# Sample-state outer products and the prompt-state stores: work order on PE and GpSimd, and the queue that issues the final-state stores

A Trainium2 kernel in raw Bass, reviewed for correctness before it was run.

## The reference

~~~python
import math
import jax, jax.numpy as jnp
from jax import lax
import numpy as np
D_MODEL = 1024
BATCH = 1
SEQ = 256
DEPTH = 2
DEC_BATCH = 8
DEC_SEQ = 4
PAST_LEN = 2048
PAGE_SIZE = 128
A_WIDTH = D_MODEL
A_GROUPS = 8
A_GROUP_DIM = A_WIDTH // A_GROUPS
A_CHUNK = 128
R_HEADS = 4
R_QK_DIM = D_MODEL // R_HEADS
R_V_DIM = 2 * R_QK_DIM
R_QK_WIDTH = R_HEADS * R_QK_DIM
R_V_WIDTH = R_HEADS * R_V_DIM
R_CHUNK = 128
ROPE_BASE = 10000.0
IN_COLS = 2 * A_WIDTH + 2 * R_QK_WIDTH + 2 * R_V_WIDTH + 2 * D_MODEL
N_GROUPS = 4
EXPERTS_PER_GROUP = 8
N_EXPERTS = N_GROUPS * EXPERTS_PER_GROUP
TOP_K = 2
EXPERT_DIM = 256
EPS = 1e-6
kernel_name = "hybrid_gmlp_retention_hmoe_decode_step"
def rmsnorm(x, g):
    xf = x.astype(jnp.float32)
    y = xf * lax.rsqrt(jnp.mean(xf * xf, axis=-1, keepdims=True) + EPS)
    return (y * g.astype(jnp.float32)).astype(x.dtype)
def layernorm(x, g, b):
    xf = x.astype(jnp.float32)
    mu = jnp.mean(xf, axis=-1, keepdims=True)
    var = jnp.mean(jnp.square(xf - mu), axis=-1, keepdims=True)
    y = (xf - mu) * lax.rsqrt(var + EPS) * g.astype(jnp.float32) + b.astype(jnp.float32)
    return y.astype(x.dtype)
def head_groupnorm(y):
    mu = jnp.mean(y, axis=-1, keepdims=True)
    var = jnp.mean(jnp.square(y - mu), axis=-1, keepdims=True)
    return (y - mu) * lax.rsqrt(var + EPS)
def rotary(x, pos):
    half = x.shape[-1] // 2
    inv_freq = jnp.power(ROPE_BASE, -jnp.arange(half, dtype=jnp.float32) / half)
    ang = pos.astype(jnp.float32)[:, None] * inv_freq[None, :]
    cos = jnp.cos(ang)[None, :, None, :]
    sin = jnp.sin(ang)[None, :, None, :]
    xf = x.astype(jnp.float32)
    x1, x2 = xf[..., :half], xf[..., half:]
    return jnp.concatenate([x1 * cos - x2 * sin, x1 * sin + x2 * cos], axis=-1)
def chunk_spatial_gating(u, v, w_s, b_s):
    B, T, _ = v.shape
    t_pad = -(-T // A_CHUNK) * A_CHUNK
    vp = jnp.pad(v, ((0, 0), (0, t_pad - T), (0, 0)))
    n = t_pad // A_CHUNK
    vg = vp.reshape(B, n, A_CHUNK, A_GROUPS, A_GROUP_DIM)
    causal = jnp.tril(jnp.ones((A_CHUNK, A_CHUNK), dtype=bool))
    ws = jnp.where(causal[None], w_s, jnp.zeros_like(w_s))
    mixed = jnp.einsum("gts,bnsgc->bntgc", ws, vg) + b_s.T[None, None, :, :, None]
    mixed = mixed.reshape(B, t_pad, A_WIDTH)[:, :T]
    return u * mixed
def retention(q, k, v, r0, chunk):
    B, T, H, dk = q.shape
    dv = v.shape[-1]
    n = T // chunk
    log_g = jnp.log1p(-jnp.power(2.0, -5.0 - jnp.arange(H, dtype=jnp.float32)))
    idx = jnp.arange(chunk, dtype=jnp.float32)
    diff = idx[:, None] - idx[None, :]
    decay_mask = jnp.where(diff >= 0, jnp.exp(log_g[:, None, None] * jnp.maximum(diff, 0.0)), 0.0)
    xi = jnp.exp(log_g[:, None] * (idx + 1.0))
    zeta = jnp.exp(log_g[:, None] * (chunk - 1.0 - idx))
    chunk_decay = jnp.exp(log_g * chunk)
    def to_chunks(a):
        return a.astype(jnp.float32).reshape(B, n, chunk, H, a.shape[-1]).transpose(1, 0, 3, 2, 4)
    qc, kc, vc = to_chunks(q), to_chunks(k), to_chunks(v)
    def step(r, inp):
        qi, ki, vi = inp
        scores = jnp.einsum("bhtd,bhsd->bhts", qi, ki) * decay_mask[None]
        inner = jnp.einsum("bhts,bhse->bhte", scores, vi)
        cross = jnp.einsum("bhtd,bhde->bhte", qi, r) * xi[None, :, :, None]
        r_new = r * chunk_decay[None, :, None, None] + jnp.einsum("bhsd,bhse->bhde", ki * zeta[None, :, :, None], vi)
        return r_new, inner + cross
    r_final, out = lax.scan(step, r0.astype(jnp.float32), (qc, kc, vc))
    out = out.transpose(1, 0, 3, 2, 4).reshape(B, T, H, dv)
    return out, r_final
def token_mixing(h, pos, r0, p, l):
    B, T, _ = h.shape
    z = h @ p["w_in"][l]
    sizes = [A_WIDTH, A_WIDTH, R_QK_WIDTH, R_QK_WIDTH, R_V_WIDTH, R_V_WIDTH, D_MODEL, D_MODEL]
    u, v, q, k, vr, gr, ga, gb = jnp.split(z, np.cumsum(sizes)[:-1].tolist(), axis=-1)
    u = jax.nn.gelu(u)
    v = layernorm(jax.nn.gelu(v), p["ln_v_g"][l], p["ln_v_b"][l])
    a = chunk_spatial_gating(u, v, p["w_s"][l], p["b_s"][l])
    q = rotary(q.reshape(B, T, R_HEADS, R_QK_DIM), pos)
    k = rotary(k.reshape(B, T, R_HEADS, R_QK_DIM), pos) * (R_QK_DIM ** -0.5)
    vr = vr.reshape(B, T, R_HEADS, R_V_DIM)
    chunk = R_CHUNK if T % R_CHUNK == 0 else T
    y, r_new = retention(q, k, vr, r0, chunk)
    y = head_groupnorm(y).reshape(B, T, R_V_WIDTH).astype(h.dtype)
    b = jax.nn.silu(gr) * y
    merged = jax.nn.sigmoid(ga) * (a @ p["w_a_out"][l]) + jax.nn.sigmoid(gb) * (b @ p["w_b_out"][l])
    return merged @ p["w_o"][l], r_new.astype(r0.dtype), v
def hier_moe(h, p, l):
    B, T, D = h.shape
    N = B * T
    x = h.reshape(N, D)
    g_logits = (x @ p["w_router_group"][l] + p["b_router_group"][l]).astype(jnp.float32)
    g_prob = jax.nn.softmax(g_logits, axis=-1)
    g_w, g_idx = lax.top_k(g_prob, 1)
    e_logits = (x @ p["w_router_expert"][l] + p["b_router_expert"][l]).astype(jnp.float32)
    e_logits = e_logits.reshape(N, N_GROUPS, EXPERTS_PER_GROUP)
    sel = jnp.broadcast_to(g_idx[:, :, None], (N, 1, EXPERTS_PER_GROUP))
    e_in = jnp.take_along_axis(e_logits, sel, axis=1)[:, 0]
    e_val, e_idx = lax.top_k(e_in, TOP_K)
    e_w = jax.nn.softmax(e_val, axis=-1) * g_w
    expert_id = g_idx * EXPERTS_PER_GROUP + e_idx
    combine = jnp.sum(jax.nn.one_hot(expert_id, N_EXPERTS, dtype=jnp.float32) * e_w[..., None], axis=1)
    gate = jnp.einsum("nd,edf->nef", x, p["w_gate"][l])
    up = jnp.einsum("nd,edf->nef", x, p["w_up"][l])
    hid = jax.nn.silu(gate) * up * combine[..., None].astype(x.dtype)
    out = jnp.einsum("nef,efd->nd", hid, p["w_down"][l])
    return out.reshape(B, T, D)
def run_trunk(x, c, pos, r_init, p):
    r_out, v_out = [], []
    silu_c = jax.nn.silu(c)
    for l in range(DEPTH):
        mod = silu_c @ p["w_mod"][l] + p["b_mod"][l]
        sh1, sc1, gt1, sh2, sc2, gt2 = jnp.split(mod[:, None, :], 6, axis=-1)
        h = rmsnorm(x, p["norm1_g"][l]) * (1.0 + sc1) + sh1
        if r_init is None:
            r0 = jnp.zeros((x.shape[0], R_HEADS, R_QK_DIM, R_V_DIM), jnp.float32)
        else:
            r0 = r_init[l]
        mix, r_new, v_rows = token_mixing(h, pos, r0, p, l)
        x = x + gt1 * mix
        h = rmsnorm(x, p["norm2_g"][l]) * (1.0 + sc2) + sh2
        x = x + gt2 * hier_moe(h, p, l)
        r_out.append(r_new)
        v_out.append(v_rows)
    return rmsnorm(x, p["final_g"]), jnp.stack(r_out), jnp.stack(v_out)
def setup_inputs(seed: int = 0) -> dict:
    key = jax.random.key(seed)
    ks = jax.random.split(key, 24)
    nrm = jax.random.normal
    D = D_MODEL
    f32 = jnp.float32
    return {
        "x_prompt": nrm(ks[0], (BATCH, SEQ, D), f32),
        "x_sample": nrm(ks[1], (DEC_BATCH, DEC_SEQ, D), f32),
        "state_ret": 0.05 * nrm(ks[2], (DEPTH, DEC_BATCH, R_HEADS, R_QK_DIM, R_V_DIM), f32),
        "c_prompt": nrm(ks[3], (BATCH, D), f32),
        "c_sample": nrm(ks[4], (DEC_BATCH, D), f32),
        "w_mod": 0.5 * D ** -0.5 * nrm(ks[5], (DEPTH, D, 6 * D), f32),
        "b_mod": 0.02 * nrm(ks[6], (DEPTH, 6 * D), f32),
        "norm1_g": 1.0 + 0.02 * nrm(ks[7], (DEPTH, D), f32),
        "w_in": D ** -0.5 * nrm(ks[8], (DEPTH, D, IN_COLS), f32),
        "ln_v_g": 1.0 + 0.02 * nrm(ks[9], (DEPTH, A_WIDTH), f32),
        "ln_v_b": 0.02 * nrm(ks[10], (DEPTH, A_WIDTH), f32),
        "w_s": A_CHUNK ** -0.5 * nrm(ks[11], (DEPTH, A_GROUPS, A_CHUNK, A_CHUNK), f32),
        "b_s": 1.0 + 0.02 * nrm(ks[12], (DEPTH, A_GROUPS, A_CHUNK), f32),
        "w_a_out": A_WIDTH ** -0.5 * nrm(ks[13], (DEPTH, A_WIDTH, D), f32),
        "w_b_out": R_V_WIDTH ** -0.5 * nrm(ks[14], (DEPTH, R_V_WIDTH, D), f32),
        "w_o": D ** -0.5 * nrm(ks[15], (DEPTH, D, D), f32),
        "norm2_g": 1.0 + 0.02 * nrm(ks[16], (DEPTH, D), f32),
        "w_router_group": D ** -0.5 * nrm(ks[17], (DEPTH, D, N_GROUPS), f32),
        "b_router_group": 0.01 * nrm(ks[18], (DEPTH, N_GROUPS), f32),
        "w_router_expert": D ** -0.5 * nrm(ks[19], (DEPTH, D, N_EXPERTS), f32),
        "b_router_expert": 0.01 * nrm(ks[20], (DEPTH, N_EXPERTS), f32),
        "w_gate": D ** -0.5 * nrm(ks[21], (DEPTH, N_EXPERTS, D, EXPERT_DIM), f32),
        "w_up": D ** -0.5 * nrm(ks[22], (DEPTH, N_EXPERTS, D, EXPERT_DIM), f32),
        "w_down": EXPERT_DIM ** -0.5 * nrm(ks[23], (DEPTH, N_EXPERTS, EXPERT_DIM, D), f32),
        "final_g": 1.0 + 0.02 * nrm(jax.random.fold_in(key, 99), (D,), f32),
    }
def reference(x_prompt, x_sample, state_ret, c_prompt, c_sample, w_mod, b_mod, norm1_g, w_in,
              ln_v_g, ln_v_b, w_s, b_s, w_a_out, w_b_out, w_o, norm2_g, w_router_group,
              b_router_group, w_router_expert, b_router_expert, w_gate, w_up, w_down, final_g):
    p = dict(w_mod=w_mod, b_mod=b_mod, norm1_g=norm1_g, w_in=w_in, ln_v_g=ln_v_g, ln_v_b=ln_v_b,
             w_s=w_s, b_s=b_s, w_a_out=w_a_out, w_b_out=w_b_out, w_o=w_o, norm2_g=norm2_g,
             w_router_group=w_router_group, b_router_group=b_router_group,
             w_router_expert=w_router_expert, b_router_expert=b_router_expert,
             w_gate=w_gate, w_up=w_up, w_down=w_down, final_g=final_g)
    pos_prompt = jnp.arange(x_prompt.shape[1], dtype=jnp.int32)
    pos_sample = PAST_LEN + jnp.arange(x_sample.shape[1], dtype=jnp.int32)
    y_prompt, state_ret_prompt, _ = run_trunk(x_prompt, c_prompt, pos_prompt, None, p)
    y_sample, state_ret_sample, state_chunk_v_sample = run_trunk(x_sample, c_sample, pos_sample, state_ret, p)
    return (y_prompt, y_sample, state_ret_prompt, state_ret_sample, state_chunk_v_sample)
_drawn_inputs = setup_inputs
def setup_inputs(seed=0):
    import zlib
    import numpy as np
    out = dict(_drawn_inputs(seed))
    spreads = {}
    factors = {'ln_v_g': 2.761,
     'ln_v_b': 2.86,
     'b_s': 7.474,
     'norm2_g': 3.329,
     'b_router_group': 8.0,
     'b_router_expert': 6.963,
     'final_g': 2.856}
    for name, (base, spread) in spreads.items():
        noise = np.random.default_rng([zlib.crc32(name.encode()), seed]).standard_normal(out[name].shape)
        drawn = base * np.exp(spread * noise) if base else spread * noise
        out[name] = __import__('jax').numpy.asarray(drawn.astype(out[name].dtype))
    for name, factor in factors.items():
        out[name] = (out[name] * factor).astype(out[name].dtype)
    return out
~~~

## The kernel before

This version passed the check below.

Parts that the change does not touch are left out, as marked.

~~~python
import math
from contextlib import ExitStack
import numpy as np
import concourse.bass as bass
from concourse import mybir
D = 1024
SEQ = 256
DEPTH = 2
NB, NT = 8, 4
NS = NB * NT
TOK = SEQ + NS
PAST = 2048
P = 128
KT = D // P
HEADS, DK, DV = 4, 256, 512
QKW, VW = HEADS * DK, HEADS * DV
GROUPS, PER_GROUP, FE = 4, 8, 256
NE = GROUPS * PER_GROUP
ROWS = 1 + NB
EPS = 1e-6
SLOT = 4096
RING = 4
CAP = 64
OCAP = 128
PACK = 2 * TOK
HEAD = TOK + CAP
TAIL = PACK - HEAD
HGW = PACK + OCAP
PAIRS = NE // 2
NOVER = (2 * TOK) // (CAP + 1)
MODS = 12
SLOT_STEPS = (
# ... lines 33 to 36 left out
SLOT_OF = {s: n for n, s in enumerate(SLOT_STEPS)}
TOKEN_SLOTS = len(SLOT_STEPS)
MOE_SLOTS = NE // 2 * 3
LAYER_SLOTS = TOKEN_SLOTS + MOE_SLOTS
AHEAD = 6
# ... lines 42 to 71 left out
STEPS = [layer_steps(l) for l in range(DEPTH)]
LAST_MODS = [[("mod", (1, i)) for i in range(4, AHEAD)], []]
GROUPS_OF_MODS = {
# ... lines 75 to 81 left out
FOLD_OF = {m: (l, name, n) for (l, name), group in GROUPS_OF_MODS.items() for n, m in enumerate(group)}
YBANK = 7
# ... lines 84 to 141 left out
LOADS, LAST_TILE = [], {}
# ... lines 143 to 159 left out
LOAD_AT = {key: n for n, key in enumerate(LOADS)}
assert len(LOADS) == DEPTH * LAYER_SLOTS
HALVED = [key[1][0] == "pair" for key in LOADS]
REST_TURN = [sum(HALVED[n % RING:n + 1:RING]) for n in range(len(LOADS))]
MOD_TURN = {m: n for n, m in enumerate(key[1][1] for key in LOADS if key[1][0] == "mod")}
# ... lines 165 to 178 left out
CONSTS = {}
# ... lines 180 to 190 left out
CW = _at
CFIRST = P + ROWS + 1
PFIRST = 6 * KT + 2 * KT
PARAMS = {}
# ... lines 195 to 201 left out
PW = _at
def decay(head):
    return math.log1p(-(2.0 ** (-5 - head)))
def constants():
# ... lines 206 to 219 left out
    pos = np.concatenate([np.arange(SEQ), np.tile(PAST + np.arange(NT), NB)]).astype(f)
# ... lines 221 to 252 left out
QK_AT = 0
MERGED_AT = QK_AT + 2 * KT * TOK
VV_AT = MERGED_AT + KT * TOK
SG_AT = VV_AT + 2 * VW + DV
WORK = SG_AT + 2 * VW + DV
TURNS = 6
SUM_BANKS = (6, 7, 2, 3, 4, 5)
VARS = 3 + 2 * HEADS + 1
LN_DONE = 3
B_DONE = 2 * HEADS + 1
NORMS = 2 * DEPTH
SAMPLES = slice(SEQ, TOK)
TTILES = ((0, P), (1, P), (2, NS))
def build(nc, stream, consts, params, x_in, c_in, gfin, y_out, state_out, state_sample_out, v_out):
    f32, i32 = mybir.dt.float32, mybir.dt.int32
    ALU, ACT, AX = mybir.AluOpType, mybir.ActivationFunctionType, mybir.AxisListType
    with ExitStack() as ctx:
        def sb(name, shape, dt=f32):
            return ctx.enter_context(nc.sbuf_tensor(name, shape, dt))
        def sem(name):
            return ctx.enter_context(nc.semaphore(name))
# ... lines 274 to 303 left out
        ps = [ctx.enter_context(nc.psum_tensor(f"ps{b}", [P, 512], f32)) for b in range(8)]
# ... lines 305 to 444 left out
        def norm_of(l, n):
            return 2 * l + n - 1
        def tiles(l, step, names):
            return [(l, step, name) for name in names]
        def mod_of(l):
            return mods[:, l, :, :]
        def row(ap, index):
            return ap[bass.ds(index, 1), :, :].rearrange("o p w -> (o p) w")
        block = ctx.enter_context(nc.Block())
        @block.sync
        def _(sp):
            def load(n):
                sp.dma_start(ring[n % RING][:, :], row(stream, row_of(LOADS[n]))).then_inc(slot_loaded[n % RING], 16)
            def load_half(n, half):
                cols = slice(half * SLOT // 2, (half + 1) * SLOT // 2)
                landed = rest_of_slot if half else slot_loaded
                sp.dma_start(ring[n % RING][:, cols], row(stream, row_of(LOADS[n]))[:, cols]).then_inc(landed[n % RING], 16)
            sp.dma_start(cT[:, :, :], c_in).then_inc(c_loaded, 16)
            sp.dma_start(xT[:, :, :], x_in).then_inc(x_loaded, 16)
            sp.dma_start(prm[:, 0:PFIRST], params[0, :, 0:PFIRST]).then_inc(head_loaded, 16)
            sp.dma_start(bias_next[:, :], params[1, :, 0:6 * KT]).then_inc(head_loaded, 16)
            sp.dma_start(cst[:, 0:CFIRST], consts[:, 0:CFIRST]).then_inc(head_loaded, 16)
            for n in range(RING):
                load(n)
            for n in range(RING, len(LOADS)):
                if n == RING + 1:
                    sp.dma_start(cst[:, CFIRST:CW], consts[:, CFIRST:CW]).then_inc(rest_loaded, 16)
                    sp.dma_start(gfs[:, :], gfin).then_inc(rest_loaded, 16)
                    sp.dma_start(prm[:, PFIRST:PW], params[0, :, PFIRST:PW]).then_inc(params_loaded[0], 16)
                before = LOADS[n - RING]
                if before in STATE_TURN:
                    sp.wait_ge(state_stored[n % RING], 16 * STATE_TURN[before])
                elif HALVED[n] and HALVED[n - RING] and before[1][2] < 2:
                    sp.wait_ge(half_read, before[0] * PAIRS + before[1][1] + 1)
                else:
                    wait_made(sp, LAST_TILE[before])
                if HALVED[n]:
                    load_half(n, 0)
                    if HALVED[n - RING] and before[1][2] < 2:
                        wait_made(sp, LAST_TILE[before])
                    load_half(n, 1)
                else:
                    load(n)
            for half in range(4):
                sp.wait_ge(y_ready, 2 * half + 2)
                sp.dma_start(y_out[:, 2 * half:2 * half + 2, :], hT[:, 2 * half:2 * half + 2, :]).then_inc(y_stored, 16)
            sp.wait_ge(y_stored, 64)
        @block.gpsimd
        def _(pool):
            pool.memset(ones[:, :], 1.0).then_inc(setup_done, 1)
            pool.memset(novf[:, :], 0.0).then_inc(setup_done, 1)
            pool.wait_ge(rest_loaded, 32)
            def inverse_root(l, n):
                pool.wait_ge(var_ready, l * VARS + n + 1)
                if n >= 5:
                    pool.wait_ge(b_ready, l * B_DONE + n - 4)
                m = n % 2
                pool.tensor_tensor(rstd[:, m:m + 1], moments[:, m, 1:2], C("eps"), ALU.add)
                pool.drain()
                pool.tensor_tensor(rstd[:, m:m + 1], rstd[:, m:m + 1], C("half"), ALU.pow).then_inc(rstd_ready, 1)
            for l in range(DEPTH):
                if l > 0:
                    pool.wait_ge(x_ready, (norm_of(l, 1) - 1) * KT + 1)
                    pool.dma_start(prm[:, PFIRST:PW], params[l, :, PFIRST:PW]).then_inc(params_loaded[l], 16)
                pool.wait_ge(params_loaded[l], 16)
                wss = cut(R("wss"), 2, NS)
# ... lines 511 to 513 left out
                pool.affine_select(out=wst, in_=wst, compare_op=ALU.is_ge, fill=0.0, base=0,
                                   pattern=[[0, 8], [1, P]], channel_multiplier=-1).then_inc(mask_ready, 1)
                n_var = 0
                for step in STEPS[l]:
                    kind, i = step
                    if step == ("v", 1):
                        inverse_root(l, 0)
                        inverse_root(l, 1)
                        n_var = 2
                    elif step == ("lnfold", 1):
                        inverse_root(l, n_var)
                        n_var += 1
                        pool.wait_ge(ln_ready, l * LN_DONE + LN_DONE)
                        pool.dma_start(row(v_out, l), work[:, VV_AT + 2 * D:VV_AT + 2 * D + 2 * P]).then_inc(v_stored, 16)
                        pool.memset(prm[:, ln_at:ln_at + 2 * D], 0.0).then_inc(qm_zero, 1)
                    elif kind == "st":
                        if i == 0:
                            wait_reads(pool, [(l, ("kts", 0), "t")])
                        if i >= 2:
                            wait_made(pool, (l, ("st", i - 2), f"1{HEADS - 1}"))
                        pool.tensor_tensor(kzm[:, i % 2, :], kzs[:, :], C("zetas")[:, i:i + 1].broadcast_to([P, DK]), ALU.mult).then_inc(kzm_ready, 1)
                    elif kind == "r1":
                        inverse_root(l, n_var)
                        n_var += 1
                    elif kind == "y":
                        inverse_root(l, n_var)
                        n_var += 1
                        wait_reads(pool, tiles(l, step, ("f0", "f1")))
                        pool.dma_start(row(state_out, l * HEADS + i), r1[:, i % 2, :, :].rearrange("p d e -> p (d e)")).then_inc(rf_stored, 16)
                    elif kind == "ysum":
                        inverse_root(l, n_var)
                        n_var += 1
                    elif kind == "o":
                        for f in range(max(1, 4 * i), min(4 * i + 4, KT - 1)):
                            pool.wait_ge(square_ready, norm_of(l, 2) * KT + f + 1)
                            if f > 1:
                                pool.drain()
                            pool.tensor_tensor(square[2][:, 0, :], square[2][:, 0, :], square[2][:, f, :], ALU.add).then_inc(sum_ready, 1)
                assert n_var == VARS
                pool.wait_ge(tables_ready, l + 1)
                if l + 1 < DEPTH:
                    pool.dma_start(prm[:, 0:PFIRST], params[l + 1, :, 0:PFIRST]).then_inc(head_next, 16)
                first = pool.value_load(novi[0:1, 0:1], min_val=0, max_val=DEPTH * NOVER)
                number = pool.value_load(novi[0:1, 1:2], min_val=0, max_val=NOVER)
                with pool.If(number > 0):
                    wait_made(pool, (l, ("pair", 0), f"g{KT // 2 - 1}"))
                    with pool.Fori(0, number) as n:
                        o = first + n
                        gu = pool.value_load(otab[0:1, 0, bass.ds(n, 1)], min_val=0, max_val=LAYER_SLOTS - 1)
                        dn = pool.value_load(otab[0:1, 1, bass.ds(n, 1)], min_val=0, max_val=LAYER_SLOTS - 1)
                        half = pool.value_load(otab[0:1, 2, bass.ds(n, 1)], min_val=0, max_val=1)
                        halves = stream.rearrange("s p (q w) -> s q p w", q=2)
                        pool.wait_ge(over_gu_made, o + 1)
                        pool.dma_start(ovw, row(stream, l * LAYER_SLOTS + gu)).then_inc(over_gu_loaded, 16)
                        pool.wait_ge(over_down_made, o + 1)
                        pool.dma_start(ovd[:, 0:2 * D], halves[bass.ds(l * LAYER_SLOTS + dn, 1), bass.ds(half, 1), :, :].rearrange("s q p w -> (s q p) w")).then_inc(over_down_loaded, 16)
            pool.wait_ge(v_stored, 16 * DEPTH)
            pool.wait_ge(rf_stored, 16 * HEADS * DEPTH)
            for r in range(RING):
                if _stores[r]:
                    pool.wait_ge(state_stored[r], 16 * _stores[r])
        @block.tensor
        def _(pe):
            pending = []
            def mm(out, lhsT, rhs, start, stop, **k):
                return nc.tensor.matmul(out, lhsT, rhs, start=start, stop=stop, **k)
            def transposed(out, in_, ident):
                return mm(out, in_, ident, True, True, is_transpose=True)
            def slot(l, key):
                n = LOAD_AT[l, key]
                pe.wait_ge(slot_loaded[n % RING], 16 * (n // RING + 1))
                return ring[n % RING]
            def wait_rest(l, key):
                n = LOAD_AT[l, key]
                pe.wait_ge(rest_of_slot[n % RING], 16 * REST_TURN[n])
            def ss(m, key, f):
# ... lines 590 to 602 left out
            def token_major(l, step):
                w = cut(slot(l, step)[:, :], KT, 512)
                m = norm_of(l, 1)
                for tt in range(2):
                    out = wait_free(pe, (l, step, f"p{tt}"))
                    for k in range(KT):
                        if step == ("v", 0) and tt == 0:
                            pe.wait_ge(affine_ready, m * KT + k + 1)
                        last = mm(out[:, :], hT[:, k, tt * P:tt * P + P], w[:, k, :], k == 0, k == KT - 1)
# ... lines 612 to 615 left out
                for k in range(KT):
                    for j in range(4):
                        last = mm(out[32 * j:32 * j + 32, 0:P], hT[:, k, SAMPLES], w[:, k, j * P:j * P + P],
                                  k == 0, k == KT - 1, skip_group_check=True)
                made(last, (l, step, "s"))
            def fold_pending(group=None):
                if not pending or group is not None and FOLD_OF[pending[0][1][1]][0:2] != group:
                    return
                l, step = pending.pop()
# ... lines 625 to 633 left out
            def mod_product(l, step):
                w = cut(slot(l, step)[:, :], KT, 512)
                out = wait_free(pe, (l, step, "modp"))
                for half in range(2):
                    for j in range(4):
                        last = mm(out[32 * j:32 * j + 32, :], cT[:, 2 * j + half, :], w[:, 2 * j + half, :],
                                  half == 0, half == 1, skip_group_check=True)
                made(last, (l, step, "modp"))
                fold_pending()
                pending.append((l, step))
            def gather(keys, four, cols, at):
                for k in range(4 * four, 4 * four + 4):
                    out = wait_free(pe, keys[k % 4]) if at == 0 else ps[bank(keys[k % 4])]
                    for tt in range(2):
                        mm(out[:, at:at + cols.stop - cols.start], htok[:, tt, k * P:k * P + P], psel[:, tt, cols], tt == 0, False, skip_group_check=True)
                for k in range(4 * four, 4 * four + 4):
                    rows = slice(32 * (k % 4), 32 * (k % 4) + 32)
                    out = ps[bank(keys[k % 4])][:, at:at + cols.stop - cols.start]
                    last = mm(out, htok[rows, 2, four * P:four * P + P], psel[rows, 2, cols], False, True, skip_group_check=True)
                    if at + 2 * (cols.stop - cols.start) > 512:
                        made(last, keys[k % 4])
# ... lines 655 to 662 left out
            for l in range(DEPTH):
                for step in STEPS[l]:
# ... lines 665 to 676 left out
                    elif step == ("rstd", 2):
                        out = wait_free(pe, (l, "ss2"))
                        pe.wait_ge(sum_ready, (l + 1) * (KT - 2))
                        mm(out[:, 0:TOK], ones[:, :], square[2][:, 0, :], True, False)
                        pe.wait_ge(square_ready, norm_of(l, 2) * KT + KT)
                        made(mm(out[:, 0:TOK], ones[:, :], square[2][:, KT - 1, :], False, True), (l, "ss2"))
                    elif kind in ("v", "vr", "gr"):
                        token_major(l, step)
                    elif kind in ("u", "ga", "q", "k", "gb"):
                        if l == 0 and step == ("u", 0):
                            pe.wait_ge(rest_loaded, 32)
                        feature_major(l, step, hT)
# ... lines 689 to 717 left out
                    elif kind == "kts":
                        out = wait_free(pe, (l, step, "t"), [(l, (m, s), f"c{c}") for m in "qk" for s in range(2) for c in range(4)])
                        for dt in range(2):
                            for h in range(HEADS):
                                last = mm(out[32 * h:32 * h + 32, dt * P:dt * P + P], kT[:, 2 * h + dt, SAMPLES], C("ident"),
                                          True, True, skip_group_check=True)
                        made(last, (l, step, "t"))
                    elif kind == "scs":
                        out = wait_free(pe, (l, step, "t"))
                        for dt in range(2):
                            for h in range(HEADS):
                                last = mm(out[32 * h:32 * h + 32, 0:NS], kT[:, 2 * h + dt, SAMPLES], qT[:, 2 * h + dt, SAMPLES],
                                          dt == 0, dt == 1, skip_group_check=True)
                        made(last, (l, step, "t"))
                    elif kind == "kt":
# ... lines 733 to 737 left out
                    elif kind == "sc":
# ... lines 739 to 743 left out
                        made(last, (l, step, "t"))
                    elif kind == "r1":
                        values = vr[:, 0, i * DV:i * DV + DV]
                        for dt in range(2):
# ... lines 748 to 752 left out
                    elif kind == "y":
                        values = vr[:, 1, i * DV:i * DV + DV]
                        out = wait_free(pe, (l, step, "y1"))
                        mm(out[:, :], scT[:, 1, :], values, True, False)
                        pe.wait_ge(qx_ready, l * HEADS + i + 1)
                        for dt in range(2):
                            wait_reads(pe, [(l, ("r1", i), f"r{dt}")])
                            last = mm(out[:, :], qx[:, dt, :], r1[:, i % 2, dt, :], False, dt == 1)
                        made(last, (l, step, "y1"))
                        for dt in range(2):
                            out = wait_free(pe, (l, step, f"f{dt}"))
                            made(mm(out[:, :], kz[:, 1, dt * P:dt * P + P], values, True, True), (l, step, f"f{dt}"))
                    elif kind == "st":
                        out = ps[YBANK]
                        if i == 0:
                            wait_free(pe, (l, "ysample"), [(l, ("scs", 0), "t")] + [(l, ("vr", m), "s") for m in range(4)])
                            mm(out[:, :], scs[:, :], vrs, True, False, skip_group_check=True)
                            pe.wait_ge(qm_ready, l + 1)
                        state = cut(slot(l, step)[:, :], HEADS, 2, DV)
                        for dt in range(2):
                            for h in range(HEADS):
                                last = mm(out[32 * h:32 * h + 32, :], qm[:, i, 2 * h + dt, :], state[:, h, dt, :],
                                          False, i == NB - 1 and dt == 1, skip_group_check=True)
                        if i == NB - 1:
                            made(last, (l, "ysample"))
                        pe.wait_ge(kzm_ready, l * NB + i + 1)
                        for dt in range(2):
                            for h in range(HEADS):
                                wait_free(pe, (l, step, f"{dt}{h}"))
                            for h in range(HEADS):
                                key = (l, step, f"{dt}{h}")
                                made(mm(ps[bank(key)][:, :], kzm[32 * h:32 * h + 32, i % 2, dt * P:dt * P + P],
                                        vrs[32 * h:32 * h + 32, :], True, True), key)
                    elif kind == "bts":
                        pe.wait_ge(b_ready, l * B_DONE + B_DONE)
                        out = wait_free(pe, (l, step, "t"))
                        for c in range(4):
                            last = transposed(out[:, c * P:c * P + P], sgs[:, c * P:c * P + P], C("ident"))
                        made(last, (l, step, "t"))
                    elif kind == "bt":
                        out = wait_free(pe, (l, step, "t"))
                        tt, q = i // 4, i % 4
                        for c in range(4):
                            last = transposed(out[:, c * P:c * P + P], sg[:, tt, q * DV + c * P:q * DV + c * P + P], C("ident"))
                        made(last, (l, step, "t"))
                    elif kind == "logits":
                        wr = cut(R("wr"), KT, 36)
                        m = norm_of(l, 2)
                        out = wait_free(pe, (l, step, "lg"))
                        pe.wait_ge(samples_ready, m + 1)
                        for k in range(KT):
                            pe.wait_ge(affine_ready, m * KT + k + 1)
                            last = mm(out[0:36, 0:TOK], wr[:, k, :], hT[:, k, :], k == 0, k == KT - 1)
                        made(last, (l, step, "lg"))
                    elif kind == "htok":
                        for j in range(5):
# ... lines 809 to 818 left out
                            else:
                                for half in range(2):
                                    for kk in range(4):
                                        last = mm(out[32 * kk:32 * kk + 32, half * P:half * P + P], hT[:, 4 * half + kk, SAMPLES], C("ident"),
                                                  True, True, skip_group_check=True)
                            made(last, (l, step, f"h{j}"))
                    elif kind == "busy":
                        for _ in range(i):
                            mm(ps[YBANK][:, P:P + SEQ], ones[:, :], xT[:, 0, 0:SEQ], True, True)
                    elif kind == "place":
                        pe.wait_ge(counts_ready, l * 3 + 1)
                        out = cut(wait_free(pe, (l, step, "pos"))[:, 0:3 * NE], 3, NE)
                        for tt, rows in TTILES:
                            mm(out, ones[0:rows, :], to_tiles(above[0:rows, tt, :], 3), tt == 0, False, skip_group_check=True)
                        mm(out[:, 0, :], C("tri"), cnt[:, 0, :], False, False, skip_group_check=True)
                        mm(out[:, 1:3, :], ones[:, :], to_tiles(cnt[:, 0, :], 2), False, False, skip_group_check=True)
                        mm(out[:, 1, :], C("tri"), cnt[:, 1, :], False, False, skip_group_check=True)
                        mm(out[:, 2, :], ones[:, :], cnt[:, 1, :], False, False, skip_group_check=True)
                        made(mm(out[:, 2, :], C("tri_copies")[0:NS, :], cnt[0:NS, 2, :], False, True, skip_group_check=True), (l, step, "pos"))
                        out = wait_free(pe, (l, step, "cnt"))
                        mm(out[0:NE, 0:1], cnt[:, 0, :], ones[:, 0:1], True, False)
                        mm(out[0:NE, 0:1], cnt[:, 1, :], ones[:, 0:1], False, False)
                        made(mm(out[0:NE, 0:1], cnt[0:NS, 2, :], ones[0:NS, 0:1], False, True), (l, step, "cnt"))
                    elif kind == "gather":
                        pe.wait_ge(sel_ready, l * 2 + 1)
                        for four in range(2):
# ... lines 845 to 850 left out
                            else:
                                wait_reads(pe, tiles(l, ("htok", 0), [f"h{j}" for j in range(5)]))
                            gather(tiles(l, step, [f"g{k}" for k in range(4 * four, 4 * four + 4)]), four, slice(0, HEAD), 0)
                        pe.wait_ge(sel_ready, l * 2 + 2)
                        gather(tiles(l, ("pair", 0), [f"g{n}" for n in range(4)]), 0, slice(HEAD, PACK), 0)
                for p in range(PAIRS):
                    pair = ("pair", p)
# ... lines 858 to 860 left out
                    for k in range(KT):
# ... lines 862 to 865 left out
                        for q in range(2):
                            last = mm(out[64 * q:64 * q + 64, :], xs_of(p)[:, k, CAP * q:CAP * q + CAP], w[q][:, k, :],
                                      k == 0, k == KT - 1, skip_group_check=True)
                    made(last, (l, pair, "gu"))
                    if p == 0:
                        gather(tiles(l, pair, [f"g{n}" for n in range(4)]), 1, slice(HEAD, PACK), TAIL)
                        pe.wait_ge(counts_ready, l * 3 + 3)
                        for tt, rows in TTILES:
# ... lines 874 to 878 left out
                        with pe.If(number > 0):
                            wait_reads(pe, tiles(l, pair, [f"g{n}" for n in range(KT // 2)] + ["bc0", "bc1", "bc2"]))
                            with pe.Fori(0, number) as n:
                                o = first + n
# ... lines 883 to 906 left out
                    if p >= 1:
                        wait_reads(pe, tiles(l, ("pair", p - 1), ("y0", "y1")))
                        pe.wait_ge(pt_ready, l * PAIRS + p)
                        scatter(l, p - 1, range(0, 6))
# ... lines 911 to 918 left out
                    for half in range(2):
                        out = wait_free(pe, (l, pair, f"y{half}"), [(l, pair, "t")])
                        for f in range(2):
                            for q in range(2):
                                last = mm(out[64 * q:64 * q + 64, :], hidT[:, f * P + 64 * q:f * P + 64 * q + 64],
                                          w[:, q, f, half * 512:half * 512 + 512], f == 0, f == 1, skip_group_check=True)
                        made(last, (l, pair, f"y{half}"))
                m, key = norm_of(l + 1, 1), (l + 1, "ss1")
                for step in LAST_MODS[l][0:1]:
                    mod_product(l, step)
                wait_reads(pe, tiles(l, ("pair", PAIRS - 1), ("y0", "y1")))
                pe.wait_ge(pt_ready, l * PAIRS + PAIRS)
                for ft in range(KT):
                    scatter(l, PAIRS - 1, [ft])
                    if ft >= 3:
                        ss(m, key, ft - 3)
                for f in range(KT - 3, KT):
                    ss(m, key, f)
                for step in LAST_MODS[l][1:]:
                    mod_product(l, step)
                fold_pending()
        @block.scalar
        def _(act):
            def apply(out, in_, func, **k):
                return act.activation(out, in_, func, **k)
            def store_state(l, b):
                wait_reads(act, [(l, ("st", b), f"1{HEADS - 1}")])
                r = LOAD_AT[l, ("st", b)] % RING
                act.dma_start(row(state_sample_out, l * NB + b), ring[r][:, :]).then_inc(state_stored[r], 16)
            def square_of(m, f):
                if m == 0:
                    act.wait_ge(x_loaded, 16)
                else:
                    act.wait_ge(x_ready, (m - 1) * KT + f + 1)
                apply(square[2 - (m + 1) % 2][:, f, :], xT[:, f, :], ACT.Square).then_inc(square_ready, 1)
            def load_sqrt():
                apply(spare[:, :], C("eps"), ACT.Sqrt)
            def root(key):
                out = wait_made(act, key)
                taken(apply(rms, out[:, 0:TOK], ACT.Sqrt, scale=1.0 / D, bias=C("eps")), key)
            def mod_out(l, step):
                out = wait_made(act, (l, step, "modp"))
                taken(apply(modp[:, MOD_TURN[step[1]] % 2, :], out[:, :], ACT.Copy), (l, step, "modp"))
            def silu_gate(out, dst, experts):
                gate = cut(out, experts, 2, 64)[:, :, 0, :]
                return apply(dst, gate, ACT.Silu)
            def windows(l, p):
                if p == 0:
                    act.wait_ge(offsets_ready, l + 1)
                    wait_reads(act, tiles(l, ("gather", 0), [f"g{k}" for k in range(KT)]))
                if p == 1:
                    wait_reads(act, tiles(l, ("pair", 0), [f"g{k}" for k in range(KT // 2)]))
                    act.wait_ge(tables_ready, l + 1)
                at = [act.value_load(offi[0:1, 2 * p + q:2 * p + q + 1], min_val=0, max_val=PACK) for q in range(2)]
# ... lines 973 to 979 left out
            for l in range(DEPTH):
                n_var = 3
                for step in STEPS[l]:
# ... lines 983 to 985 left out
                    elif kind == "rstd":
                        if i == 1 and l == 0:
                            for f in range(KT):
                                square_of(0, f)
# ... lines 990 to 1005 left out
                    elif kind == "u":
                        if l == 0 and i == 0:
                            act.wait_ge(rest_loaded, 32)
                        for c in range(4):
# ... lines 1010 to 1016 left out
                    elif kind in ("vr", "gr"):
                        if step == ("vr", 0):
                            act.wait_ge(v_stored, l * 16 + 16)
                        dst, dsts, func = (vr, vrs, ACT.Copy) if kind == "vr" else (sg, sgs, ACT.Silu)
                        for tt in range(2):
                            out = wait_made(act, (l, step, f"p{tt}"))
                            heads = cut(dst[:, tt, :], HEADS, DV)[:, :, i * P:i * P + P]
                            taken(apply(heads, cut(out[:, :], HEADS, P), func), (l, step, f"p{tt}"))
                        out = wait_made(act, (l, step, "s"))
                        taken(apply(dsts[:, i * P:i * P + P], out[:, 0:P], func), (l, step, "s"))
                    elif kind == "st" and i >= 1:
                        store_state(l, i - 1)
                    elif kind == "kts":
                        out = wait_made(act, (l, step, "t"))
                        taken(apply(kzs[:, :], out[:, 0:DK], ACT.Copy), (l, step, "t"))
                    elif kind == "kt":
                        out = wait_made(act, (l, step, "t"))
                        taken(apply(kz[:, :, :], cut(out[:, :], 2, DK), ACT.Copy, scale=C("zeta")[:, i:i + 1]), (l, step, "t"))
                    elif kind in ("r1", "y"):
                        if kind == "r1":
                            if i >= 2:
                                act.wait_ge(rf_stored, l * (16 * HEADS) + 16 * (i - 1))
                            for dt in range(2):
                                out = wait_made(act, (l, step, f"r{dt}"))
                                taken(apply(r1[:, i % 2, dt, :], out[:, :], ACT.Copy), (l, step, f"r{dt}"))
                        c = 0 if kind == "r1" else 1
                        wait_reads(act, [(l, step, f"y{c}")])
                        act.wait_ge(rstd_ready, l * VARS + n_var + 1)
                        rows = sg[:, c, i * DV:i * DV + DV]
                        apply(rows, rows, ACT.Copy, scale=rstd[:, n_var % 2:n_var % 2 + 1]).then_inc(b_ready, 1)
                        n_var += 1
                    elif kind == "ysum":
                        store_state(l, NB - 1)
                        wait_reads(act, [(l, "ysample")])
                        act.wait_ge(rstd_ready, l * VARS + n_var + 1)
                        apply(sgs, sgs, ACT.Copy, scale=rstd[:, n_var % 2:n_var % 2 + 1]).then_inc(b_ready, 1)
                        n_var += 1
                    elif kind == "bts":
                        out = wait_made(act, (l, step, "t"))
                        for c in range(4):
                            dst = bT.rearrange("p (h c) t -> p h c t", c=4)[:, :, c, SAMPLES]
                            last = apply(dst, cut(out[:, c * P:c * P + P], HEADS, NS), ACT.Copy)
                        taken(last, (l, step, "t"))
                    elif kind == "bt" and i % 2 == 0:
                        out = wait_made(act, (l, step, "t"))
                        tt, q = i // 4, i % 4
                        taken(apply(bT[:, 4 * q:4 * q + 4, tt * P:tt * P + P], cut(out[:, :], 4, P), ACT.Copy), (l, step, "t"))
                    elif kind == "o":
                        if i == 0:
                            load_sqrt()
                        for f in range(4 * i, 4 * i + 4):
# ... lines 1068 to 1093 left out
                for p in range(PAIRS):
# ... lines 1095 to 1097 left out
                    if p == 0:
# ... lines 1099 to 1108 left out
                        with act.If(number > 0):
                            wait_reads(act, tiles(l, pair, [f"g{k}" for k in range(KT // 2)]))
                            with act.Fori(0, number) as n:
                                o = first + n
# ... lines 1113 to 1140 left out
        def _(dve):
# ... lines 1142 to 1298 left out
            def offsets(l):
# ... lines 1300 to 1316 left out
                for n, one in enumerate((oh1, oh2)):
# ... lines 1318 to 1320 left out
                    settle()
                dve.wait_ge(rf_stored, (l + 1) * 16 * HEADS)
                for tt, rows in TTILES:
                    eye = C("ident")[0:rows, 0:rows].rearrange("p (o t) -> p o t", o=1).broadcast_to([rows, 4, rows])
# ... lines 1325 to 1357 left out
            for l in range(DEPTH):
                n_var = 3
                for step in STEPS[l]:
# ... lines 1361 to 1495 left out
                    elif kind == "ysum":
                        settle()
                        out = wait_made(dve, (l, "ysample"))
                        moments_of([out[:, :]], n_var, l)
                        settle()
# ... lines 1501 to 1528 left out
                for p in range(PAIRS):
# ... lines 1530 to 1534 left out
                    if p == 0:
                        wait_reads(dve, tiles(l, pair, ("bc0", "bc1", "bc2")))
                        first = dve.value_load(novi[0:1, 0:1], min_val=0, max_val=DEPTH * NOVER)
                        number = dve.value_load(novi[0:1, 1:2], min_val=0, max_val=NOVER)
# ... lines 1539 to 1589 left out
def kernel(**inputs):
# ... lines 1591 to 1633 left out
    for ll in range(DEPTH + 1):
# ... lines 1635 to 1648 left out
        put("bss", every(np.tile(a["b_s"][l][:, :NT], (1, NB))))
# ... lines 1650 to 1668 left out
    args = [nc.dram_tensor(n, v.shape, mybir.dt.from_np(v.dtype), kind="ExternalInput").ap() for n, v in arrays.items()]
    args += [nc.dram_tensor(n, s, mybir.dt.from_np(np.dtype(f)), kind="ExternalOutput").ap() for n, s in outs.items()]
# ... lines 1671 to 1684 left out
~~~

## The change

The change shortens the retention part of each layer. GpSimd prepares the zeta-scaled keys `kzm` one sample ahead. PE issues the outer products of one half of the key dimension as soon as that half's query products are done, so the Vector engine can start updating the state sooner. The stores of the final prompt state move from the GpSimd queue to the ScalarE queue, so GpSimd no longer waits for the `f0`/`f1` tiles, and the closing wait moves to sync.

~~~diff
--- before.py
+++ after.py
@@ -488,8 +488,9 @@
             for half in range(4):
                 sp.wait_ge(y_ready, 2 * half + 2)
                 sp.dma_start(y_out[:, 2 * half:2 * half + 2, :], hT[:, 2 * half:2 * half + 2, :]).then_inc(y_stored, 16)
             sp.wait_ge(y_stored, 64)
+            sp.wait_ge(rf_stored, 16 * HEADS * DEPTH)
         @block.gpsimd
         def _(pool):
             pool.memset(ones[:, :], 1.0).then_inc(setup_done, 1)
             pool.memset(novf[:, :], 0.0).then_inc(setup_done, 1)
@@ -528,19 +529,18 @@
                         pool.memset(prm[:, ln_at:ln_at + 2 * D], 0.0).then_inc(qm_zero, 1)
                     elif kind == "st":
                         if i == 0:
                             wait_reads(pool, [(l, ("kts", 0), "t")])
-                        if i >= 2:
-                            wait_made(pool, (l, ("st", i - 2), f"1{HEADS - 1}"))
-                        pool.tensor_tensor(kzm[:, i % 2, :], kzs[:, :], C("zetas")[:, i:i + 1].broadcast_to([P, DK]), ALU.mult).then_inc(kzm_ready, 1)
+                        for b in range(2) if i == 0 else range(i + 1, min(i + 2, NB)):
+                            if b >= 2:
+                                wait_made(pool, (l, ("st", b - 2), f"1{HEADS - 1}"))
+                            pool.tensor_tensor(kzm[:, b % 2, :], kzs[:, :], C("zetas")[:, b:b + 1].broadcast_to([P, DK]), ALU.mult).then_inc(kzm_ready, 1)
                     elif kind == "r1":
                         inverse_root(l, n_var)
                         n_var += 1
                     elif kind == "y":
                         inverse_root(l, n_var)
                         n_var += 1
-                        wait_reads(pool, tiles(l, step, ("f0", "f1")))
-                        pool.dma_start(row(state_out, l * HEADS + i), r1[:, i % 2, :, :].rearrange("p d e -> p (d e)")).then_inc(rf_stored, 16)
                     elif kind == "ysum":
                         inverse_root(l, n_var)
                         n_var += 1
                     elif kind == "o":
@@ -567,9 +567,8 @@
                         pool.dma_start(ovw, row(stream, l * LAYER_SLOTS + gu)).then_inc(over_gu_loaded, 16)
                         pool.wait_ge(over_down_made, o + 1)
                         pool.dma_start(ovd[:, 0:2 * D], halves[bass.ds(l * LAYER_SLOTS + dn, 1), bass.ds(half, 1), :, :].rearrange("s q p w -> (s q p) w")).then_inc(over_down_loaded, 16)
             pool.wait_ge(v_stored, 16 * DEPTH)
-            pool.wait_ge(rf_stored, 16 * HEADS * DEPTH)
             for r in range(RING):
                 if _stores[r]:
                     pool.wait_ge(state_stored[r], 16 * _stores[r])
         @block.tensor
@@ -768,22 +767,24 @@
                             wait_free(pe, (l, "ysample"), [(l, ("scs", 0), "t")] + [(l, ("vr", m), "s") for m in range(4)])
                             mm(out[:, :], scs[:, :], vrs, True, False, skip_group_check=True)
                             pe.wait_ge(qm_ready, l + 1)
                         state = cut(slot(l, step)[:, :], HEADS, 2, DV)
-                        for dt in range(2):
-                            for h in range(HEADS):
-                                last = mm(out[32 * h:32 * h + 32, :], qm[:, i, 2 * h + dt, :], state[:, h, dt, :],
-                                          False, i == NB - 1 and dt == 1, skip_group_check=True)
-                        if i == NB - 1:
-                            made(last, (l, "ysample"))
-                        pe.wait_ge(kzm_ready, l * NB + i + 1)
-                        for dt in range(2):
+                        def outer(dt):
                             for h in range(HEADS):
                                 wait_free(pe, (l, step, f"{dt}{h}"))
                             for h in range(HEADS):
                                 key = (l, step, f"{dt}{h}")
                                 made(mm(ps[bank(key)][:, :], kzm[32 * h:32 * h + 32, i % 2, dt * P:dt * P + P],
                                         vrs[32 * h:32 * h + 32, :], True, True), key)
+                        for dt in range(2):
+                            for h in range(HEADS):
+                                last = mm(out[32 * h:32 * h + 32, :], qm[:, i, 2 * h + dt, :], state[:, h, dt, :],
+                                          False, i == NB - 1 and dt == 1, skip_group_check=True)
+                            if i == NB - 1 and dt == 1:
+                                made(last, (l, "ysample"))
+                            if dt == 0:
+                                pe.wait_ge(kzm_ready, l * NB + i + 1)
+                            outer(dt)
                     elif kind == "bts":
                         pe.wait_ge(b_ready, l * B_DONE + B_DONE)
                         out = wait_free(pe, (l, step, "t"))
                         for c in range(4):
@@ -944,8 +945,11 @@
             def store_state(l, b):
                 wait_reads(act, [(l, ("st", b), f"1{HEADS - 1}")])
                 r = LOAD_AT[l, ("st", b)] % RING
                 act.dma_start(row(state_sample_out, l * NB + b), ring[r][:, :]).then_inc(state_stored[r], 16)
+            def store_final(l, h):
+                wait_reads(act, tiles(l, ("y", h), ("f0", "f1")))
+                act.dma_start(row(state_out, l * HEADS + h), r1[:, h % 2, :, :].rearrange("p d e -> p (d e)")).then_inc(rf_stored, 16)
             def square_of(m, f):
                 if m == 0:
                     act.wait_ge(x_loaded, 16)
                 else:
@@ -1033,8 +1037,10 @@
                         out = wait_made(act, (l, step, "t"))
                         taken(apply(kz[:, :, :], cut(out[:, :], 2, DK), ACT.Copy, scale=C("zeta")[:, i:i + 1]), (l, step, "t"))
                     elif kind in ("r1", "y"):
                         if kind == "r1":
+                            if i >= 1:
+                                store_final(l, i - 1)
                             if i >= 2:
                                 act.wait_ge(rf_stored, l * (16 * HEADS) + 16 * (i - 1))
                             for dt in range(2):
                                 out = wait_made(act, (l, step, f"r{dt}"))
@@ -1045,8 +1051,9 @@
                         rows = sg[:, c, i * DV:i * DV + DV]
                         apply(rows, rows, ACT.Copy, scale=rstd[:, n_var % 2:n_var % 2 + 1]).then_inc(b_ready, 1)
                         n_var += 1
                     elif kind == "ysum":
+                        store_final(l, HEADS - 1)
                         store_state(l, NB - 1)
                         wait_reads(act, [(l, "ysample")])
                         act.wait_ge(rstd_ready, l * VARS + n_var + 1)
                         apply(sgs, sgs, ACT.Copy, scale=rstd[:, n_var % 2:n_var % 2 + 1]).then_inc(b_ready, 1)
~~~

## The check

The check is the build for the chip, then a run in the instruction-level simulator with its race detector on. The run must end, and the outputs must be finite and agree with the reference within bounds. The ways it can end:

A. it passes
B. a data race: two accesses to the same memory (SBUF, PSUM or DRAM) that nothing orders, a PSUM bank conflict among them
C. a semaphore race: a wait that different increments can meet, or an increment or clear that is not ordered with a wait and can change what the wait sees
D. deadlock or hang: instructions wait on each other for ever, whether the build finds the cycle, the simulator stops, or the run times out
E. NaN or inf turns up in an output or on the way
F. wrong values: finite, but they differ from the reference by more than the check allows
G. a read of memory that was never written or still holds another tile's data, or an access out of bounds
H. the build refuses the kernel: no space, an operand or instruction that the hardware rules do not allow, or a check of the builder such as low-precision accumulation
I. the chip stops the program with an error

## The review, before the run

**State slot, PE against the in-place update (highest risk).** Previously all eight `qm` matmuls of a sample came before any outer product. Now `outer(0)` is made while PE still has to read `state[:, h, 1, :]`. The consumer of tile `0h` may then update the ring slot while the dt=1 reads run.

The slot is cut as `HEADS, 2, DV`, and tile `{dt}{h}` is the product for `state[:, h, dt, :]`. Updating on `0h` therefore touches only columns whose query products were already issued, and PE runs in order. This closes if the Vector code, which is not shown, updates one `(dt, h)` block per tile. One PSUM bank and one key per block, and `store_state` waiting on `1{HEADS-1}`, both point that way.

**PSUM.** `ysample` accumulates in bank 7 from sample 0 to 7. Outer products of other samples already ran between its matmuls, so they do not use bank 7. Their `start=True` clears bits only in their own bank, which agrees with the Trainium skill's PSUM page. The accumulation order in bank 7 is unchanged.

At sample 7, `ysample` is now made after `00..03` and still before `10..13`. That is harmless if `made` counts per bank. Tiles such as the gather tiles, held open across others, suggest it does.

**`kzm` counts.** Step 0 makes b=0 and 1; steps 1 to 6 make b=2 to 7; step 7 has `range(8, 8)`. That is 8 per layer, matching `kzm_ready >= l * NB + i + 1`. Writing b=i+1 reuses the half read by sample i-1, and the pool waits for `("st", b - 2)`, tile `13`, PE's last outer product of that sample.

In layer 1, b=0 and 1 follow the read of the `kts` tile, which PE makes after layer 0's sample 7. The old code gave b=1 no further explicit wait either.

**Deadlock.** The pool at sample i now waits for PE's sample i-1. That needs `kzm` i-1, already produced, and bank reads belonging to steps up to sample i-1. None needs pool work from a later step.

ScalarE at `r1` i now waits for `f0`/`f1` of `y` i-1. `kz` is a single buffer, and its rewrite at `kt` i is protected only by PE order, so `y` i-1 must precede `kt` i and `r1` i. `ysum` must follow head 3. `bts` waits for all nine `b_ready` counts, which is consistent with that, though the step list is not shown.

**`rf_stored` and `r1`.** There are four stores per layer: heads 0 to 2 at `r1` 1 to 3, head 3 at `ysum`. That makes 64 per layer, matching the Vector wait `(l + 1) * 16 * HEADS` and sync's 128. Overwriting `r1[:, i % 2]` at i=2 needs store 0 and waits 16; at i=3 it needs store 1 and waits 32, the count of both stores. Each store waits for both Vector updates first. Layer 1's first overwrite is covered by the Vector wait in `offsets`, as before.

At i=2, store 1 is issued just before the wait for 16, so two DMAs on one semaphore may be in flight. The Trainium skill's DMA page warns that such a partial wait can be filled by the later transfer. That version passed, and all increments still come from a single queue. One new element is that the queue is ScalarE's hardware one. This place deserves the least trust.

**Removed pool wait.** `inverse_root` keeps `var_ready` and, from n=5, `b_ready >= l * B_DONE + n - 4`, so `rstd` reuse does not depend on the removed `f0`/`f1` wait. For n=3 and 4, the earlier users are covered by `ln_ready`.

**Safe on a line each.** The DMA shapes and rows are unchanged, and ScalarE already issues similar stores. The closure `outer` runs at once with current `l`, `step` and `i`. State values and arithmetic are the same. Sync's closing wait replaces the pool's.

Chances: A 80%, B 6%, C 6%, D 4%, E 0.5%, F 2%, G 0.5%, H 0.5%, I 0.5%.

Forecast: A

## The result

The version failed with a semaphore race.

~~~text
SemaphoreRace: Activation (I-7466) waits for semaphore $154 rf_stored >= 16, which can be met by Activation (I-7447) (incremented it to 16) and also by Activation (I-7464) (incremented it to 32): on hardware the wait may pass after either.
~~~

## The repair

A later version passed the same check. Against the failing version:

~~~diff
--- before.py
+++ after.py
@@ -1032,22 +1032,22 @@
                         store_state(l, i - 1)
                     elif kind == "kts":
                         out = wait_made(act, (l, step, "t"))
                         taken(apply(kzs[:, :], out[:, 0:DK], ACT.Copy), (l, step, "t"))
                     elif kind == "kt":
                         out = wait_made(act, (l, step, "t"))
                         taken(apply(kz[:, :, :], cut(out[:, :], 2, DK), ACT.Copy, scale=C("zeta")[:, i:i + 1]), (l, step, "t"))
                     elif kind in ("r1", "y"):
                         if kind == "r1":
+                            if i >= 2:
+                                act.wait_ge(rf_stored, l * (16 * HEADS) + 16 * (i - 1))
                             if i >= 1:
                                 store_final(l, i - 1)
-                            if i >= 2:
-                                act.wait_ge(rf_stored, l * (16 * HEADS) + 16 * (i - 1))
                             for dt in range(2):
                                 out = wait_made(act, (l, step, f"r{dt}"))
                                 taken(apply(r1[:, i % 2, dt, :], out[:, :], ACT.Copy), (l, step, f"r{dt}"))
                         c = 0 if kind == "r1" else 1
                         wait_reads(act, [(l, step, f"y{c}")])
                         act.wait_ge(rstd_ready, l * VARS + n_var + 1)
                         rows = sg[:, c, i * DV:i * DV + DV]
                         apply(rows, rows, ACT.Copy, scale=rstd[:, n_var % 2:n_var % 2 + 1]).then_inc(b_ready, 1)
                         n_var += 1
~~~

## Why

**The fault.** The four final-state stores of a layer all raise one semaphore, `rf_stored`, by 16 each. ScalarE reuses the two halves `r1[:, i % 2]`, so before head i overwrites a half it waits until head i-2 has been stored:

`act.wait_ge(rf_stored, l * (16 * HEADS) + 16 * (i - 1))`

The change put a new store directly above that wait, in the same `r1` branch:

`if i >= 1: store_final(l, i - 1)`

ScalarE's order in layer 0 is then as follows.

- At `r1` 1 it issues the store of head 0, which takes the count to 16. No `rf_stored` wait follows there, because that wait needs `i >= 2`.
- At `r1` 2 it issues the store of head 1, which takes the count to 32.
- Still at `r1` 2 it waits for 0 * 64 + 16 * 1 = 16.

When the wait executes, 32 units have been issued and only 16 are asked for. No printed wait has confirmed head 0's store before head 1's starts adding to the same count. The threshold can therefore be filled by either store, or by a mixture such as 15 from one and 1 from the other.

This is the tool's message. The wait for 16 occurs only at l = 0, i = 2. The other values asked of `rf_stored` in the printed code are 32 in layer 0, 80 and 96 in layer 1, 64 and 128 in the Vector waits, and 128 on sync. I-7466 is that wait, I-7447 is the store of head 0 and I-7464 the store of head 1.

By the same count, `r1` 3 issues head 2's store (48) and then waits for 32, and layer 1 repeats both cases. The run stopped at the first, so the others are not run.

**The repair.** It changes only the order of these two statements: the wait now stands above `store_final`. At `r1` 2 ScalarE waits for 16 with only head 0's store issued, so a single increment can meet the wait. Head 1's store is issued afterwards by the same engine. At `r1` 3 it waits for 32 with exactly two stores issued, and then issues the third. In layer 1 the thresholds 80 and 96 again equal everything issued so far.

This is a cure. The threshold equals the total issued, so passing the wait means that every earlier store has landed. The wait cannot block for ever, because head 0's store is already issued at `r1` 1. ScalarE would have stood at this wait anyway; only the issue of the next store moves later.

At `ysum` head 3's store may be in flight together with head 2's. The next printed wait in each layer asks for the full 64 or 128, so neither store can stand in for the other.

The `kzm` lookahead, the `outer(dt)` reordering and the closing `sp.wait_ge(rf_stored, 16 * HEADS * DEPTH)` have nothing to do with the fault. The repair leaves all three as they are, and the repaired version passed.

**Not settled.** No printed message says why the earlier version passed. There GpSimd issued head 1's store at `y` 1, after the reads of `f0` and `f1`, while the wait was on ScalarE. The step list and the Vector code of these steps are left out. The printed `pool.drain()` in `inverse_root`, which GpSimd ran between head 0's store and head 1's, likely kept head 1's store behind head 0's.

## On a chip

It could do harm: the Trainium skill's page "DMA: Bandwidth & Descriptors" states that when two DMAs in flight share a semaphore, early engine completions of the second can fill the count before the first has fully landed, and reports this seen on trn2. Here ScalarE could then write head 2's `r1` tiles into the half that head 0's store is still reading, so part of head 0's rows in `state_out` would be wrong. No chip run is shown, and since head 0's store is issued a whole head earlier the window may rarely open.

## The review in hindsight

The review found the cause and chose another letter. It wrote "At i=2, store 1 is issued just before the wait for 16, so two DMAs on one semaphore may be in flight", cited the matching warning and named this the place of least trust. It then gave C only 6%.

The step that went wrong is the dismissal: "The old code had the same pattern: the pool issued store 1 during `y` 1, with nothing making it wait for store 0. That version passed, and all increments still come from a single queue."

Two things were assumed there. The first is that the old arrangement was equivalent. The store and the wait then sat on different engines, and the pool ran the `pool.drain()` of `inverse_root` between head 0's store and head 1's, so a pass of that version could not be carried over. The second is that one queue makes completions safe. The DMA page cited just before says completion is not FIFO per issuing engine.

The changed lines pointed to the fault before any run. On one engine, in program order, the code issues up to 32 and then waits for 16. Comparing units issued with units awaited at that line shows that the wait has two possible sources, unless an omitted line holds head 1's store until head 0's has landed. The review had that comparison in hand, in "store 1 is issued just before the wait for 16", and set it aside because the old version had passed.

## What to carry to other kernels

When a DMA is moved to another queue or engine, recount for each wait on its semaphore how much has been issued by the time the wait executes. If more than the threshold can have been issued while an earlier DMA is still unconfirmed, a later DMA can help to meet the wait, and sharing a queue does not prevent it. Where a wait guards buffer reuse, see that the next DMA on the same semaphore is issued after it, or give each in-flight slot its own semaphore. A pass of the earlier arrangement does not settle the question once the issuing engine has changed.
